# A change to a kernel

A Trainium2 kernel in Tile for eight cores. Each change is traced through the code before it is run; then its result is given, and at the end why.

## The inputs

From the reference program:

~~~python
D_MODEL = 1024
BATCH = 1
SEQ = 256
DEPTH = 2
CONV_DIM = 512
CONV_WIDTH = 31
SB_HEADS = 8
SB_HEAD_DIM = 64
SB_DIM = SB_HEADS * SB_HEAD_DIM
SB_BLOCK = 128
GLA_HEADS = 4
GLA_DK = 128
GLA_DV = 128
GLA_KDIM = GLA_HEADS * GLA_DK
GLA_VDIM = GLA_HEADS * GLA_DV
GLA_GATE_RANK = 16
GLA_GATE_TAU = 16.0
GLA_CHUNK = 64
N_BRANCH = 3
IN_SIZES = (2 * CONV_DIM, 3 * SB_DIM, GLA_KDIM, GLA_KDIM, GLA_VDIM, GLA_VDIM, GLA_GATE_RANK, N_BRANCH * D_MODEL)
IN_COLS = 2 * CONV_DIM + 3 * SB_DIM + 2 * GLA_KDIM + 2 * GLA_VDIM + GLA_GATE_RANK + N_BRANCH * D_MODEL
D_FF = 2816
N_EXPERTS = 8
TOP_K = 2
D_FF_EXPERT = 3584
N_ADA = 6
EPS = 1e-6
kernel_name = 'hybrid_gated_conv_stickbreak_gla_moe'
_drawn_inputs = setup_float32
def setup_float32(seed: int = 0) -> dict:
    key = jax.random.key(0)
    ks = iter(jax.random.split(key, 40))
    def nrm(shape, scale):
        return jax.random.normal(next(ks), shape, jnp.float32) * scale
    def gain(shape):
        return 1.0 + nrm(shape, 0.02)
    L = DEPTH
    ND = (DEPTH + 1) // 2
    NM = DEPTH // 2
    return {
        'x': nrm((BATCH, SEQ, D_MODEL), 1.0),
        'c': nrm((BATCH, D_MODEL), 1.0),
        'ada_w': nrm((L, D_MODEL, N_ADA * D_MODEL), 0.5 * D_MODEL ** -0.5),
        'ada_b': nrm((L, N_ADA * D_MODEL), 0.02),
        'mix_pre_g': gain((L, D_MODEL)),
        'mix_post_g': gain((L, D_MODEL)),
        'ffn_pre_g': gain((L, D_MODEL)),
        'ffn_post_g': gain((L, D_MODEL)),
        'w_in': nrm((L, D_MODEL, IN_COLS), D_MODEL ** -0.5),
        'gla_a2': nrm((L, GLA_GATE_RANK, GLA_KDIM), GLA_GATE_RANK ** -0.5),
        'gla_a_b': nrm((L, GLA_KDIM), 0.02),
        'conv_dw': nrm((L, CONV_WIDTH, CONV_DIM), CONV_WIDTH ** -0.5),
        'conv_dw_b': nrm((L, CONV_DIM), 0.02),
        'conv_ln_g': gain((L, CONV_DIM)),
        'conv_ln_b': nrm((L, CONV_DIM), 0.02),
        'gla_norm_g': gain((L, GLA_VDIM)),
        'w_conv_out': nrm((L, CONV_DIM, D_MODEL), CONV_DIM ** -0.5),
        'w_sb_out': nrm((L, SB_DIM, D_MODEL), SB_DIM ** -0.5),
        'w_gla_out': nrm((L, GLA_VDIM, D_MODEL), GLA_VDIM ** -0.5),
        'w_o': nrm((L, D_MODEL, D_MODEL), D_MODEL ** -0.5),
        'ffn_w_gate': nrm((ND, D_MODEL, D_FF), D_MODEL ** -0.5),
        'ffn_w_up': nrm((ND, D_MODEL, D_FF), D_MODEL ** -0.5),
        'ffn_w_down': nrm((ND, D_FF, D_MODEL), D_FF ** -0.5),
        'router_w': nrm((NM, D_MODEL, N_EXPERTS), D_MODEL ** -0.5),
        'moe_w_gate': nrm((NM, N_EXPERTS, D_MODEL, D_FF_EXPERT), D_MODEL ** -0.5),
        'moe_w_up': nrm((NM, N_EXPERTS, D_MODEL, D_FF_EXPERT), D_MODEL ** -0.5),
        'moe_w_down': nrm((NM, N_EXPERTS, D_FF_EXPERT, D_MODEL), D_FF_EXPERT ** -0.5),
    }
def setup_float32(seed=0):
    import zlib
    import numpy as np
    out = dict(_drawn_inputs(seed))
    spreads = {}
    factors = {'mix_post_g': 2.83,
     'ffn_post_g': 4.062,
     'gla_a_b': 8.0,
     'conv_dw_b': 4.358,
     'conv_ln_g': 3.386,
     'gla_norm_g': 8.0}
    for name, (base, spread) in spreads.items():
        noise = np.random.default_rng([zlib.crc32(name.encode()), seed]).standard_normal(out[name].shape)
        drawn = base * np.exp(spread * noise) if base else spread * noise
        out[name] = __import__('jax').numpy.asarray(drawn.astype(out[name].dtype))
    for name, factor in factors.items():
        out[name] = (out[name] * factor).astype(out[name].dtype)
    return out
def setup_inputs():
    return {k: jnp.asarray(v).astype(jnp.bfloat16) for k, v in setup_float32(0).items()}
~~~

## The kernel

This version passes the check below. Parts that the changes do not touch are left out, as marked.

~~~python
from concourse import mybir
import concourse.bass as bass
F32 = mybir.dt.float32
BF = mybir.dt.bfloat16
H16 = mybir.dt.float16
AF = mybir.ActivationFunctionType
OP = mybir.AluOpType
AXL = mybir.AxisListType
AX = ("core_a", "core_b", "hbm")
HD = ("core_a", "core_b")
G8 = [list(range(8))]
EPS = 1e-6
# ... lines 13 to 40 left out
def kernel(tc, ins, outs):
    nc = tc.nc
    V, A, P, PE = nc.vector, nc.scalar, nc.gpsimd, nc.tensor
# ... lines 44 to 52 left out
    wk = wk_cm.__enter__()
    def ps(name, dt=F32, w=512):
        return psp.tile([128, w], dt, name=name, tag="bank")
# ... lines 56 to 59 left out
    def after(r, *qs):
        for q in qs:
            tc.add_manual_dep(r.ins, q.ins.name, dep, reason="order")
        return r
    def busy(n, r):
        pw = ps("warm")
        for _ in range(n):
            r = after(PE.matmul(pw[:, 0:256], lhsT=idh[:], rhs=iof[:].rearrange("p a s -> p (a s)"), start=True, stop=True), r)
        return r
    def ACT(o, i, f, **kw):
        r = A.activation(o, i, f, **kw)
        if f in (AF.Exp, AF.Ln, AF.Tanh) and phase[0] is not None:
            tc.add_manual_dep(r.ins, phase[0].ins.name, dep, reason="table phase")
            phase[1].append(r)
        return r
    def set_phase(nm):
        p = A.preload_act_table_set(nm)
# ... lines 77 to 79 left out
    def sigmoid(o, x):
        V.tensor_scalar_max(o, x, -80.0)
        ACT(o, o, AF.Exp, scale=-1.0)
        ACT(o, o, AF.Ln, bias=1.0)
        ACT(o, o, AF.Exp, scale=-1.0)
# ... lines 85 to 88 left out
    def rsqrt(o, i, eps, scale=1.0):
        ACT(o, i, AF.Ln, bias=eps, scale=scale)
        ACT(o, o, AF.Exp, scale=-0.5)
# ... lines 92 to 97 left out
    onesf = cst.tile([128, 128], F32, name="onesf")
    V.memset(onesf[:], 1.0)
# ... lines 100 to 102 left out
    P.affine_select(out=idf[:], in_=onesf[:], pattern=[[-1, 128]], compare_op=OP.is_equal, fill=0.0, base=0, channel_multiplier=1)
    idb = cst.tile([128, 128], BF, name="idb")
    V.tensor_copy(idb[:], idf[:])
    idh = cst.tile([128, 128], H16, name="idh")
    V.tensor_copy(idh[:], idf[:])
    msk = cst.tile([128, 128], F32, name="msk")
    P.affine_select(out=msk[:], in_=onesf[:], pattern=[[1, 128]], compare_op=OP.is_gt, fill=0.0, base=0, channel_multiplier=-1)
    mneg = cst.tile([128, 128], BF, name="mneg")
    V.tensor_scalar(mneg[:], msk[:], 30000.0, -30000.0, OP.mult, OP.add)
# ... lines 112 to 118 left out
    P.affine_select(out=mg[:], in_=onesf[:], pattern=[[1, 128]], compare_op=OP.is_ge, fill=0.0, base=0, channel_multiplier=-1)
# ... lines 120 to 133 left out
    selt = cst.tile([16, 128], F32, name="selt")
    V.tensor_copy(selt[:], pst[0:16, 0:128])
# ... lines 136 to 170 left out
    flight, budget, gate, lastmm = [], [6.0], [None], [None]
    sync_dep = mybir.DependencyInfo(mybir.DependencyClass.Sync, mybir.DependencyReason.DATA)
    def LD(out, in_):
        r = nc.sync.dma_start(out=out, in_=in_)
        if gate[0] is not None:
            tc.add_manual_dep(r.ins, gate[0].ins.name, sync_dep, reason="load window")
        if phase[0] is not None:
# ... lines 178 to 189 left out
    def block(kind):
        if kind == "a":
            return wp.tile([128, 7168], BF, name="blka", tag="blka", bufs=5)
        return wp.tile([128, 5120], BF, name="blkb", tag="blkb", bufs=4)
    def part(b, o, *dims):
        n = 1
        for q in dims:
            n *= q
        v = b[:, o:o + n]
        if len(dims) == 2:
            return v.rearrange("p (a f) -> p a f", a=dims[0])
        return v.rearrange("p (a c f) -> p a c f", a=dims[0], c=dims[1])
    def load_ada(l):
        adaw[l] = part(block("a"), 0, 8, 768)
# ... lines 204 to 207 left out
    def load_mixer(l):
# ... lines 209 to 211 left out
        d["a"], d["b"] = block("a"), block("b")
        d["na"] = d["nb"] = 0
        def mk(nm, shape):
# ... lines 215 to 221 left out
            return part(d[w], d["n" + w] - n, *shape[1:])
        d["mk"] = mk
        d["ag"] = mk("wag", [128, 8, 128])
        LD(d["ag"][:, :, 0:64], dyn(w, 0, 64, 64))
        LD(d["ag"][:, :, 64:128], dyn(w, 512, 64, 64))
    def load_mixer_lr(l):
        w, d, mk = ins["w_in"][l], W[l], W[l]["mk"]
        d["lr"] = mk("wlr", [128, 8, 80])
        LD(d["lr"][:, :, 0:64], dyn(w, 4096, 64, 64))
        LD(d["lr"][:, :, 64:80], w[:, 4608:4624].rearrange("(k p) f -> p k f", p=128))
    def load_mixer_k(l):
        w, d, hd, mk = ins["w_in"][l], W[l], pid // 2, W[l]["mk"]
        d["gk"] = mk("wgk", [128, 8, 128])
        LD(d["gk"][:], w[:, bass.ds(hd * 128 + 3072, 128)].rearrange("(k p) f -> p k f", p=128))
        d["gq"] = mk("wgq", [128, 8, 128])
        LD(d["gq"][:], w[:, bass.ds(hd * 128 + 2560, 128)].rearrange("(k p) f -> p k f", p=128))
        d["qk"] = mk("wqk", [128, 8, 128])
        LD(d["qk"][:, :, 0:64], dyn(w, 1024, 64, 64))
        LD(d["qk"][:, :, 64:128], dyn(w, 1536, 64, 64))
    def load_mixer_v(l):
        w, d, hd, mk = ins["w_in"][l], W[l], pid // 2, W[l]["mk"]
        d["v"] = mk("wv", [128, 8, 192])
        LD(d["v"][:, :, 0:64], dyn(w, 2048, 64, 64))
        LD(d["v"][:, :, 64:128], dyn(w, 3584, 64, 64))
        oth = hd * 256 + 64 - pid * 64
        LD(d["v"][:, :, 128:192], w[:, bass.ds(nc.snap(oth + 3584, min_val=3584, max_val=4032), 64)].rearrange("(k p) f -> p k f", p=128))
    def load_gates(l, cs=(0, 1, 2)):
        w, d = ins["w_in"][l], W[l]
        if 0 in cs:
            d["gt"] = d["mk"]("wgt", [128, 8, 3, 128])
        for c in cs:
            LD(d["gt"][:, :, c, :], dyn(w, 4624 + 1024 * c, 128, 128))
    def load_outs(l):
        d = W[l]
        d["co"] = d["mk"]("wco", [128, 8, 128])
        src = ins["w_conv_out"][l].rearrange("(r c) f -> c r f", c=64)
        LD(d["co"][0:64], src)
        LD(d["co"][64:128], src)
        d["sg"] = d["mk"]("wsg", [128, 8, 128])
        LD(d["sg"][0:64], ins["w_sb_out"][l].rearrange("(r c) f -> c r f", c=64))
        LD(d["sg"][64:128], ins["w_gla_out"][l].rearrange("(r c) f -> c r f", c=64))
        d["o"] = d["mk"]("wo", [128, 8, 128])
        LD(d["o"][:], ins["w_o"][l].rearrange("(k p) f -> p k f", p=128))
    def load_ffn(n):
        d = W[0]
        if n == "gate":
            d["fa"] = block("a")
        if n != "down":
            d[n] = part(d["fa"], 2816 * (n == "up"), 8, 352)
            LD(d[n][:], ins["ffn_w_" + n][0].rearrange("(k p) f -> p k f", p=128))
            return
        d["down"] = part(block("b"), 0, 3, 1024)
        wd = ins["ffn_w_down"][0]
        LD(d["down"][:, 0:2, :], wd[0:256].rearrange("(k p) f -> p k f", p=128))
        LD(d["down"][0:96, 2, :], wd[256:352])
    MOE = []
    def load_gu(e, b=None, halves=(0, 1)):
        if 0 in halves:
            gu = part(block("a") if b is None else b, 0, 8, 896)
        else:
            gu = GU[e]
        one = e if isinstance(e, int) else bass.ds(e, 1)
        flat = lambda w: w if isinstance(e, int) else w.rearrange("o k f -> (o k) f")
        sg = flat(ins["moe_w_gate"][0, one]).rearrange("(k p) f -> p k f", p=128)
        su = flat(ins["moe_w_up"][0, one]).rearrange("(k p) f -> p k f", p=128)
        for h in halves:
            ks = slice(4 * h, 4 * h + 4)
            LD(gu[:, ks, 0:448], sg[:, ks, :])
            LD(gu[:, ks, 448:512], su[:, ks, 384:448])
            LD(gu[:, ks, 512:896], su[:, ks, 0:384])
        if isinstance(e, int):
# ... lines 293 to 304 stand in the diff
            DN[e] = dn
        return dn
    GU, DN = [None] * 8, [None] * 8
    load_ada(0)
    small_loads()
    load_mixer(0)
    load_mixer_lr(0)
    load_mixer_k(0)
    load_mixer_v(0)
    load_gates(0)
    load_outs(0)
    vec = cst.tile([128, 84], F32, name="vec")
    prt = ps("rowsA_ps", BF, 128)
    PE.transpose(prt[:, 0:20], rowsA[:], idb[0:20, 0:20])
    V.tensor_copy(vec[:, 64:84], prt[:, 0:20])
    cT = vec[:, 64:72]
    ce = cst.tile([128, 8], F32, name="ce")
    ce_i = ACT(ce[:], cT, AF.Exp, scale=-1.0)
    cond = cst.tile([128, 8], F32, name="cond")
    sig_mul(cond[:], ce[:], cT)
    chl = cst.tile([128, 8, 2], H16, name="chl")
    V.tensor_copy(chl[:, :, 0], cond[:])
    chl_i = V.tensor_tensor(chl[:, :, 1], cond[:], chl[:, :, 0], OP.subtract)
    def gather(ev, mine, pattern, kind="repeat"):
        with tc.collective(replica_groups=G8, shared_outs=[ev], sems=1) as cc:
            (r,) = cc.sems
            inc = cc.remote_dma_broadcast_einops(ev, mine, remote_sem=r, **{kind: pattern})
            cc.wait_inc(r, inc, acquire=[ev])
    def gather2(ev, mine, pattern, kind="repeat"):
        with tc.collective(replica_groups=G8, shared_outs=list(ev), sems=len(ev)) as cc:
            inc = [cc.remote_dma_broadcast_einops(e, m, remote_sem=q, **{kind: pattern}) for e, m, q in zip(ev, mine, cc.sems)]
            for e, i, q in zip(ev, inc, cc.sems):
                cc.wait_inc(q, i, acquire=[e])
    a2f = cst.tile([16, 2, 128], F32, name="a2f")
    def late_vectors():
        V.tensor_copy(rows2[0:70, 64:128], rows2[0:70, 0:64])
        prt2 = ps("rows2_ps", BF, 128)
        PE.transpose(prt2[:, 0:70], rows2[0:70, :], idb[0:70, 0:70])
        PE.transpose(prt2[:, 70:72], rows3[:], idb[0:2, 0:2])
        vec2 = cst.tile([128, 72], F32, name="vec2")
        V.tensor_copy(vec2[:], prt2[:, 0:72])
        hvec2 = cst.tile([128, 72], F32, name="hvec2")
        hv_i.append(V.tensor_scalar_mul(hvec2[:], vec2[:], 0.5))
        gng = cst.tile([128, 2], F32, name="gng")
        V.tensor_scalar_mul(gng[:], vec2[:, 68:70], 0.5 * float(128 ** 0.5))
        after(V.tensor_copy(a2f[:], a2b[:]), hv_i[0])
        return vec2, hvec2, gng
    hv_i = []
    ADA0, late, hc_i = [], [None], [None]
    MOD = [None, None]
    def ada(l):
        pm = ps(f"ada_ps{l}")
        for j in range(6):
            for k in range(8):
                PE.matmul(pm[:, 2 * j:2 * j + 2], lhsT=adaw[l][:, k, 128 * j:128 * j + 128], rhs=chl[:, k, :], start=(k == 0), stop=(k == 7))
        m0 = wk.tile([128, 6], F32, name=f"m0_{l}")
        V.reduce_sum(m0[:], pm[:, 0:12].rearrange("p (j t) -> p j t", t=2), axis=AXL.X)
        V.tensor_add(m0[:], m0[:], vec[:, 72 + 6 * l:78 + 6 * l])
        mod = cst.tile([128, 8, 6], F32, name=f"mod{l}")
        gather(mod[:], m0[:], "R p f -> S p R f")
        MOD[l] = mod
    def modulations(l):
        later = []
        m = MOD[l][:].rearrange("p r f -> p (r f)")
        d = {}
        d["shm"] = m[:, 0:8]
        d["shf"] = m[:, 24:32]
        g = lambda i: vec[:, 16 * i + 8 * l:16 * i + 8 * l + 8]
        for nm, sc, gi in (("am", 8, 0), ("af", 32, 2)):
            t = cst.tile([128, 8], F32, name=f"{nm}{l}")
            ADA0.append(V.scalar_tensor_tensor(t[:], m[:, sc:sc + 8], 1.0, g(gi), OP.add, OP.mult))
# ... lines 376 to 389 left out
    vec2, hvec2, gng = late_vectors()
# ... lines 391 to 401 left out
    after(ACT(xq[:, 0, :], xt[:, 0, :], AF.Square, accum_out=ss[:, 0:1]), ce_i)
    r = V.scalar_tensor_tensor(xq[:, 1, :], xt[:, 1, :], 1.0, xt[:, 1, :], OP.mult, OP.mult, accum_out=ss[:, 1:2])
    after(r, chl_i, hv_i[0])
# ... lines 405 to 410 left out
    hT = wk.tile([128, 2, 8, 4, 32], H16, name="hT", tag="hT", bufs=2)
# ... lines 412 to 417 left out
    PE.matmul(prs[:, 0:256], lhsT=onesf[:], rhs=rsd[:].rearrange("p j t -> p (j t)"), start=True, stop=True)
    rsb = wk.tile([128, 256], F32, name="rsb", tag="t1k", bufs=14)
    A.copy(rsb[:], prs[:, 0:256])
# ... lines 421 to 424 left out
    A.copy(X[:], pxo[:, 0:256].rearrange("p (k t) -> p k t", k=8))
    mod_i = modulations(0)
    for k in range(8):
        o, i = hT[:, k // 4, :, k % 4, :], xT[:, k, :].rearrange("p (r t) -> p r t", r=8)
        if k % 3 == 1:
            ACT(o, i, AF.Identity, scale=MOD[0]["am"][:, k:k + 1], bias=MOD[0]["shm"][:, k:k + 1])
        else:
            r = V.tensor_scalar(o, i, MOD[0]["am"][:, k:k + 1], MOD[0]["shm"][:, k:k + 1], OP.mult, OP.add)
            if k == 6:
                for q in mod_i:
                    after(q, r)
    def sub_norm(y, gp, a32, sh, l, nm):
# ... lines 437 to 440 left out
        def total(dst, a, b):
            return PE.matmul(dst[:, 0:32 * (b - a)], lhsT=onesf[:], rhs=sr[:, a:b].rearrange("p i t -> p (i t)"), start=True, stop=True)
        r = P.tensor_tensor(v[:, 3], X[:], X[:], OP.mult)
        if nm != "f0":
            tc.add_manual_dep(r.ins, hc_i[0].ins.name, dep, reason="behind the rows")
# ... lines 446 to 450 left out
        after(fold(4, 3, slice(0, 8)), late[0])
        total(pX, 4, 5)
        sX = wk.tile([128, 32], F32, name="sX", tag="sX")
        A.copy(sX[:], pX[:, 0:32])
# ... lines 455 to 458 left out
        for i, yp in enumerate(y):
# ... lines 460 to 465 left out
            if len(y) == 1:
                after(f, r)
            else:
                after(r, f)
            PE.matmul(pn[:, 0:32], lhsT=onesf[:], rhs=sr[:, i], start=(i == 0), stop=(i == len(y) - 1))
# ... lines 471 to 478 left out
        ACT(lg[:], pn[:, 0:32], AF.Ln, bias=epst[:, 1:2])
        ACT(rs[:], lg[:], AF.Exp, scale=-0.5)
        ACT(rq[:], lg[:], AF.Exp, scale=-1.0)
# ... lines 482 to 484 left out
        V.tensor_tensor(s2[:], pA[:, 32:64], rs[:], OP.mult)
        V.tensor_tensor(s3[:], s3[:], sX[:], OP.add)
        V.tensor_tensor(s2[:], s2[:], s3[:], OP.add)
        s3_i = V.tensor_scalar_max(s2[:], s2[:], 0.0)
        rs2 = wk.tile([128, 32], F32, name="rs2", tag="rs", bufs=2)
        rsqrt(rs2[:], s2[:], epst[:, 1:2])
        P.tensor_tensor(xa[:], xa[:], bc_mid(rs[:], 8), OP.mult)
        P.tensor_tensor(yg[:], yg[:], bc_mid(rs[:], 8), OP.mult)
        P.tensor_tensor(X[:], X[:], yg[:], OP.add)
        after(V.tensor_tensor(xa[:], xa[:], Xa[:], OP.add), s3_i)
        ho = cst.tile([128, 256], H16, name="ho", tag="ho", bufs=2)
        hv = ho[:].rearrange("p (k t) -> p k t", k=8)
        for q in (slice(0, 4), slice(4, 8)):
            V.tensor_tensor(xa[:, q], xa[:, q], bc_mid(rs2[:], 4), OP.mult)
            gate[0] = V.tensor_tensor(hv[:, q], xa[:, q], bc_last(sh[:, q], 32), OP.add)
        if nm != "m1":
            return None, ho
        h32 = cst.tile([128, 8, 32], F32, name="h32", tag="h32")
        V.tensor_tensor(h32[:], xa[:], bc_last(sh, 32), OP.add)
        return h32, ho
    def gather_h(hp):
        ho = hp[1]
        hh = wk.tile([128, 2, 8, 4, 32], H16, name="hT", tag="hT", bufs=2)
        gather2([hh[:, i].rearrange("p r k t -> p r (k t)") for i in range(2)], [ho[:, 128 * i:128 * i + 128] for i in range(2)], "R p f -> S p R f")
        return hh
    def mixer(l, hT):
        d = W[l]
        def proj(name, wt, M):
            pt = ps(name)
            pv = pt[0:M, 0:256].rearrange("p (r t) -> p r t", r=8)
            for k in range(8):
                lastmm[0] = PE.matmul(pv, lhsT=wt[:, k, :], rhs=hT[:, k // 4, :, k % 4, :], start=(k == 0), stop=(k == 7))
            return pt
        def wt(nm, shape, dt=F32, bufs=1):
            n = 1
            for q in shape[1:]:
                n *= q
            sh = {"hc": "pt", "me": "pr2"}.get(nm)
            if sh:
                return wk.tile(shape, dt, name=nm, tag=sh)
            if dt == F32 and n <= 256:
                return wk.tile(shape, dt, name=nm, tag="t1k", bufs=14)
            return wk.tile(shape, dt, name=nm, tag=nm, bufs=bufs)
        set_phase("exp_and_others")
        plr = proj(f"plr{l}", d["lr"], 80)
        if l:
            load_gu(1)
            load_dn(0, (0,))
        glr = wt("glr", [16, 256])
        A.copy(glr[:], plr[64:80, 0:256])
        tl = wt("tl", [64, 256])
        ACT(tl[:], plr[0:64, 0:256], AF.Tanh, scale=0.5)
        pag = proj(f"pag{l}", d["ag"], 128)
        tg = wt("tg", [64, 256])
        ACT(tg[:], pag[64:128, 0:256], AF.Tanh, scale=0.5)
        set_phase("natural_log_exp_and_others")
        Y = wt("Y", [128, 158], H16)
        V.memset(Y[0:64, 0:30], 0.0)
        V.scalar_tensor_tensor(Y[0:64, 30:158], tg[:, 0:128], 1.0, pag[0:64, 0:128], OP.add, OP.mult)
        V.scalar_tensor_tensor(Y[64:128, 0:158], tg[:, 98:256], 1.0, pag[0:64, 98:256], OP.add, OP.mult)
        pa = ps(f"pa{l}")
        PE.matmul(pa[:, 0:256], lhsT=a2f[:, l, :], rhs=glr[:], start=True, stop=True)
        gb = vec2[:, 70 + l:71 + l]
        gs = wt("gs", [128, 256])
        V.tensor_scalar(gs[:], pa[:, 0:256], gb, 0.0, OP.add, OP.min)
        gab = wt("gab", [128, 256])
        ACT(gab[:], pa[:, 0:256], AF.Abs, bias=gb)
        ACT(gab[:], gab[:], AF.Exp, scale=-1.0)
        ACT(gab[:], gab[:], AF.Ln, bias=1.0)
        V.tensor_tensor(gs[:], gs[:], gab[:], OP.subtract)
# ... lines 555 to 561 stand in the diff
        qT = wt("qT", [64, 256], H16)
        A.mul(qT[:], pqk[0:64, 0:256], 0.125)
        kT = wt("kT", [64, 256], H16)
        V.tensor_copy(kT[:], pqk[64:128, 0:256])
        sgg = wt("sgg", [64, 256])
        V.scalar_tensor_tensor(sgg[:], tl[:], 1.0, plr[0:64, 0:256], OP.add, OP.mult)
        pc = ps(f"pc{l}")
        for j in range(31):
            PE.matmul(pc[:, 0:128], lhsT=DG[l][:, j, :], rhs=Y[:, j:j + 128], start=(j == 0), stop=(j == 30))
        c1 = wt("c1", [128, 2, 128])
# ... lines 572 to 577 stand in the diff
        zz(pz, True)
        PE.matmul(pz[:, 256:384], lhsT=kT[:, 128:256], rhs=qT[:, 128:256], start=True, stop=True)
        pgk = proj(f"pgk{l}", d["gk"], 128)
        ki = wt("ki", [128, 256])
        V.tensor_tensor(ki[:], pgk[:, 0:256], ebn[:], OP.mult)
        ke = wt("ke", [128, 4, 64])
        dec = ebp[:].rearrange("p (n c) -> p n c", n=4)[:, :, 63]
        V.tensor_tensor(ke[:], ki[:].rearrange("p (n c) -> p n c", n=4), bc_last(dec, 64), OP.mult)
        pst = ps(f"pst{l}")
        PE.matmul(pst[0:2, 0:256], lhsT=sel[:], rhs=c1[:].rearrange("p a t -> p (a t)"), start=True, stop=True)
        st = wt("st", [2, 256])
        r = V.tensor_copy(st[:], pst[0:2, 0:256])
        gate[0] = r
        if l == 0:
            load_ada(1)
            load_ffn("down")
            load_ffn("gate")
        else:
            load_dn(0, (1,))
            load_gu(2)
            load_gu(3, halves=(0,))
        ste = wt("ste", [16, 256])
        gather(ste[:], st[:], "R p f -> S (R p) f")
        za = wt("za", [128, 384])
        after(ACT(za[:], pz[:, 0:384], AF.Abs), c1_i)
        ACT(za[:], za[:], AF.Exp, scale=-1.0)
        ACT(za[:], za[:], AF.Ln, bias=1.0)
        pgq = proj(f"pgq{l}", d["gq"], 128)
        pkt = ps(f"pkt{l}")
        kef = ke[:].rearrange("p n c -> p (n c)")
        PE.transpose(pkt[:, 0:128], kef[:, 0:128], idf[:])
        PE.transpose(pkt[0:64, 128:256], kef[:, 128:192], idf[:])
        qd = wt("qd", [128, 256])
        V.scalar_tensor_tensor(qd[:], pgq[:, 0:256], float(128 ** -0.5), ebp[:], OP.mult, OP.mult)
        ket = wt("ket", [128, 2, 128])
        A.copy(ket[:, 0, :], pkt[:, 0:128])
        A.copy(ket[0:64, 1, :], pkt[0:64, 128:256])
        nl = wt("nl", [128, 3, 128], H16)
        nlf = nl[:].rearrange("p a t -> p (a t)")
        V.scalar_tensor_tensor(nlf, pz[:, 0:384], 0.0, za[:], OP.max, OP.add)
        for a in (0, 2):
            V.tensor_tensor(nl[:, a, :], nl[:, a, :], msk[:], OP.mult)
        pay = wt("pay", [128, 384], H16)
        hc = wt("hc", [128, 8, 256], H16)
        for j in range(2):
            for i in range(2):
                hc_i[0] = P.tensor_copy(hc[:, 4 * i:4 * i + 4, 128 * j:128 * j + 128].rearrange("p k (r t) -> p k r t", r=4), hT[:, i, 4 * j:4 * j + 4].rearrange("p r k t -> p k r t"))
        psc = ps(f"psc{l}")
        for j in range(2):
# ... lines 627 to 640 stand in the diff
        ACT(msq[:], pb[:, 0:128], AF.Square, scale=1.0 / 512)
# ... lines 642 to 655 stand in the diff
        pds = [pda[:, 0:128], pdb[:, 0:128], pda[:, 128:256]]
        for n in range(3):
            p0 = 64 * (n % 2)
            PE.matmul(pds[n], lhsT=ket[p0:p0 + 64, n // 2, :], rhs=vs[p0:p0 + 64, n // 2, 64:192], start=True, stop=True)
        for n in range(3):
            s = wt(f"S{n}", [128, 128])
            if n == 0:
                V.tensor_copy(s[:], pds[0])
            else:
                S_i = V.scalar_tensor_tensor(s[:], S[-1][:], ebp[:, 64 * n + 63:64 * n + 64], pds[n], OP.mult, OP.add)
            S.append(s)
        pp = ps(f"pp{l}")
        zz(pp, False)
        PE.matmul(pp[:, 0:128], lhsT=idb[:], rhs=mneg[:], start=False, stop=False)
        PE.matmul(pp[:, 0:256], lhsT=nuh[:], rhs=nlf[:, 0:256], start=False, stop=False)
        PE.matmul(pp[:, 128:256], lhsT=noh[:], rhs=nlf[:, 256:384], start=False, stop=True)
        pp2 = ps(f"pp2{l}")
# ... lines 673 to 684 stand in the diff
        osq = wt("osq", [128, 256])
        ors = wt("ors", [64, 256])
        ot = wt("ot", [64, 256])
        po = [ps(f"po{l}{j}") for j in range(2)]
        for j in range(2):
# ... lines 690 to 722 stand in the diff
        pyb, pyg = [[ps(f"{n}{l}{h}") for h in range(2)] for n in ("pyb", "pyg")]
        for r in range(8):
            fl = dict(start=(r == 0), stop=(r == 7))
            PE.matmul(pc0[:, 0:128], lhsT=d["co"][0:64, r, :], rhs=evc[0:64, r, :], **fl)
            PE.matmul(pc1[:, 0:128], lhsT=d["co"][64:128, r, :], rhs=evc[64:128, r, :], **fl)
        ma = wt("ma", [128, 256])
        V.scalar_tensor_tensor(ma[:, 0:128], eg3[0][:, 0:128], 1.0, pc0[:, 0:128], OP.add, OP.mult)
        V.scalar_tensor_tensor(ma[:, 128:256], eg3[0][:, 128:256], 1.0, pc1[:, 0:128], OP.add, OP.mult)
        mb = wt("mb", [128, 256])
        mc = wt("mc", [128, 256])
        m16 = wt("m16", [128, 256], H16)
        for h in range(2):
            cs = slice(128 * h, 128 * h + 128)
            for r in range(8):
                fl = dict(start=(r == 0), stop=(r == 7))
                PE.matmul(pyb[h][:, 0:128], lhsT=d["sg"][0:64, r, :], rhs=ev[0:64, h, r, :], **fl)
                r_ = PE.matmul(pyg[h][:, 0:128], lhsT=d["sg"][64:128, r, :], rhs=ev[64:128, h, r, :], **fl)
            V.scalar_tensor_tensor(mb[:, cs], eg3[1][:, cs], 1.0, pyb[h][:, 0:128], OP.add, OP.mult)
            V.scalar_tensor_tensor(mc[:, cs], eg3[2][:, cs], 1.0, pyg[h][:, 0:128], OP.add, OP.mult)
            V.tensor_add(mb[:, cs], mb[:, cs], ma[:, cs])
            late[0] = V.tensor_add(m16[:, cs], mb[:, cs], mc[:, cs])
# ... lines 744 to 755 stand in the diff
            for r in range(8):
                lastmm[0] = PE.matmul(py[i][:, 0:128], lhsT=d["o"][:, r, :], rhs=me[:, i, r, :], start=(r == 0), stop=(r == 7))
            gate[0] = A.mul(yo[:, 4 * i:4 * i + 4, :], py[i][:, 0:128].rearrange("p (s t) -> p s t", s=4), 0.5)
        ye = wt("ye", [128, 8, 32])
        gather(ye[:], yo[:], "R p S f -> S p R f", kind="rearrange")
        if l == 0:
            load_mixer_lr(1)
            load_mixer_k(1)
        else:
            load_gu(3, halves=(1,))
            load_gu(4, halves=(0,))
            load_dn(2, (0,))
        return ye
    def evac(pt, banks):
        for k in range(8):
            src = banks[k // 2][:, 256 * (k % 2):256 * (k % 2) + 256].rearrange("p (s t) -> p s t", s=8)
            if k % 2:
                gate[0] = V.tensor_scalar_mul(pt[:, :, k, :], src, 0.5)
            else:
                A.mul(pt[:, :, k, :], src, 0.5)
    def exchange(pt, nm):
        pr = wk.tile([128, 2, 8, 128], H16, name="pr", tag="pr2")
        last = lastmm[0]
        gather2([pr[:, i] for i in range(2)], [pt[:, :, 4 * i:4 * i + 4, :].rearrange("p s k t -> p s (k t)") for i in range(2)], "R p S f -> S p R f", kind="rearrange")
        acc = [ps(f"acc_{nm}{i}") for i in range(2)]
        for _ in range(10):
            PE.matmul(acc[0][:, 0:256], lhsT=idh[:], rhs=pt[:, 7], start=True, stop=True)
        for i in range(2):
            for r in range(8):
                lastmm[0] = PE.matmul(acc[i][:, 0:128], lhsT=idh[:], rhs=pr[:, i, r, :], start=(r == 0), stop=(r == 7))
        lastmm[0] = last
        return [a[:, 0:128].rearrange("p (k t) -> p k t", k=4) for a in acc]
    def ffn(hT):
        d = W[0]
        set_phase("exp_and_others")
        act = wk.tile([128, 3, 256], H16, name="act", tag="hs", bufs=2)
        for i, M in enumerate((128, 128, 96)):
            pg, pu = ps(f"fg{i}"), ps(f"fu{i}")
            for pt, wn in ((pg, "gate"), (pu, "up")):
                pv = pt[0:M, 0:256].rearrange("p (r t) -> p r t", r=8)
                for k in range(8):
                    lastmm[0] = PE.matmul(pv, lhsT=d[wn][:, k, 128 * i:128 * i + M], rhs=hT[:, k // 4, :, k % 4, :], start=(k == 0), stop=(k == 7))
            if i == 0:
                load_mixer_v(1)
                load_gates(1)
                load_outs(1)
            e = wk.tile([128, 256], F32, name="fe", tag="th", bufs=2)
            ACT(e[0:M], pg[0:M, 0:256], AF.Tanh, scale=0.5)
            V.scalar_tensor_tensor(e[0:M], e[0:M], 1.0, pg[0:M, 0:256], OP.add, OP.mult)
            late[0] = V.tensor_tensor(act[0:M, i, :], e[0:M], pu[0:M, 0:256], OP.mult)
        banks = [ps(f"fd{b}") for b in range(4)]
        for m in range(8):
            dst = banks[m // 2][:, 256 * (m % 2):256 * (m % 2) + 256]
            for i, M in enumerate((128, 128, 96)):
                lastmm[0] = PE.matmul(dst, lhsT=d["down"][0:M, i, 128 * m:128 * m + 128], rhs=act[0:M, i, :], start=(i == 0), stop=(i == 2))
        pt = wk.tile([128, 8, 8, 32], H16, name="pt", tag="pt", bufs=1)
        evac(pt, banks)
        modulations(1)
        set_phase("natural_log_exp_and_others")
        load_gu(0)
        return exchange(pt, "ffn")
    def route(hl, ho, idle):
        hv = ho[:].rearrange("p (k t) -> p k t", k=8)
        pl = ps("pl")
        for k in range(8):
            PE.matmul(pl[0:32, 0:8], lhsT=hv[:, k, :], rhs=rwb[:, k, :], start=(k == 0), stop=False)
        for k in range(8):
            r = PE.matmul(pl[0:32, 0:8], lhsT=hl[:, k, :], rhs=rwb[:, k, :], start=False, stop=(k == 7))
        idle(r)
# ... lines 825 to 829 left out
        ACT(ex[:], pl[0:32, 0:8], AF.Exp, bias=nm1[:])
        cmb = wk.tile([32, 8], F32, name="cmb")
        den = wk.tile([32, 1], F32, name="den")
        gate[0] = V.scalar_tensor_tensor(cmb[:], pl[0:32, 0:8], mx[:, 1:2], ex[:], OP.is_ge, OP.mult, accum_out=den[:])
# ... lines 834 to 840 left out
        gather(call[:], ct[:], "R p f -> S p R f")
        return call, ct_i
    def token_rows(ho, nm, tag):
        hr = wk.tile([32, 1024], H16, name=nm, tag=tag, bufs=1 + (tag == "th"))
        pr_ = [ps(f"{nm}_ps{i}", H16, 1024) for i in range(2)]
        for k in range(8):
            PE.transpose(pr_[k // 4][0:32, 128 * (k % 4):128 * (k % 4) + 128], ho[:, 32 * k:32 * k + 32], idh[:])
        A.copy(hr[:, 0:512], pr_[0][0:32, 0:512])
        lastmm[0] = V.tensor_copy(hr[:, 512:1024], pr_[1][0:32, 0:512])
        return hr
    def share_rows(hr, nm):
        htok = wk.tile([128, 2, 1024], H16, name=nm, tag="hT", bufs=2)
        with tc.collective(replica_groups=G8, shared_outs=[htok[:]], sems=1) as cc:
            (r,) = cc.sems
            inc = 0
            for j in range(2):
                inc += cc.remote_dma_broadcast_einops(htok[:, j, :], hr[16 * j:16 * j + 16, :], remote_sem=r, repeat="R p f -> S (R p) f")
            cc.wait_inc(r, inc, acquire=[htok[:]])
        return htok
    def moe(h32, ho):
        ET = mybir.EngineType
        INR = "counts are clamped to 1..128, and the offsets are sums of counts of 512 places"
# ... lines 863 to 873 left out
        def zero(r, *ts):
            for t in ts:
                after(PE.matmul(t[:], lhsT=zer[:, 0:128], rhs=zer[:], start=True, stop=True), r)
        call, ct_i = route(hl, ho, lambda r: zero(r, *pgs, *pus))
        def behind(r):
            tc.add_manual_dep(r.ins, ct_i.ins.name, dep, reason="behind the routing")
        xh = wk.tile([128, 256], H16, name="xh")
        behind(V.tensor_copy(xh[:], X[:].rearrange("p k t -> p (k t)")))
# ... lines 882 to 884 left out
        behind(V.tensor_scalar_mul(gow[:], MOD[1]["gf"][:, bass.ds(pid, 1)], 1.0 / 32))
# ... lines 886 to 890 left out
        PE.matmul(pgp[:, 0:128], lhsT=onesf[:], rhs=gdi[:], start=True, stop=True)
        gpr = wk.tile([128, 128], F32, name="gpr")
        A.copy(gpr[:], pgp[:, 0:128])
# ... lines 894 to 898 left out
        gate[0] = xr_i
        load_gu(4, halves=(1,))
        load_dn(2, (1,))
        load_dn(3)
        load_gu(5, wk.tile([128, 7168], BF, name="gu5", tag="gu5"))
# ... lines 904 to 906 left out
        A.copy(rk[:], prk[0:8, 0:256])
        cum = wk.tile([8, 256], F32, name="cum")
        V.tensor_tensor_scan(cum[:], onesf[0:8, 0:1].broadcast_to([8, 256]), mk_[:], 0.0, OP.mult, OP.add)
# ... lines 910 to 920 left out
        V.tensor_scalar(nn[:, 1:2], cum[:, 255:256], -128.0, 0.0, OP.add, OP.max)
        pof = ps("pof")
        PE.matmul(pof[0:8, 0:2], lhsT=msk[0:8, 0:8], rhs=nn[:], start=True, stop=True)
        PE.matmul(pof[0:8, 2:3], lhsT=onesf[0:8, 0:8], rhs=nn[:, 0:1], start=True, stop=True)
        ofs = wk.tile([8, 4], F32, name="ofs")
        V.tensor_copy(ofs[:, 0:3], pof[0:8, 0:3])
        V.tensor_tensor(ofs[:, 1:2], ofs[:, 1:2], ofs[:, 2:3], OP.add)
# ... lines 928 to 930 left out
        PE.matmul(pin[0:1, 24:25], lhsT=nn[:, 1:2], rhs=onesf[0:8, 0:1], start=True, stop=True)
# ... lines 932 to 939 left out
        P.tensor_tensor(gs_[:], gs_[:], cum[:], OP.add)
# ... lines 941 to 952 left out
        def make_G(e, b):
            for j in range(2):
                r = V.tensor_scalar(G[:, j, e, :], iof[:, b, :], posT[:, 8 * j + e:8 * j + e + 1], None, OP.is_equal)
                if e:
                    tc.add_manual_dep(r.ins, ints_i.ins.name, dep, reason="behind the counts")
        def pick(e, phs, dyn_):
            hs = wk.tile([128, 8, 128], BF, name="hs", tag="hs", bufs=2)
            for h in range(2):
                ph = phs[h]
                for k in range(4):
                    for j in range(2):
                        c0 = 512 * h + 128 * k
                        lastmm[0] = mm(ph[:, 128 * k:128 * k + 128], htok[:, j, c0:c0 + 128], G[:, j, e, :], e, dyn_, start=(j == 0), stop=(j == 1))
                dst = hs[:, 4 * h:4 * h + 4, :].rearrange("p k s -> p (k s)")
                A.copy(dst, ph[:])
            return hs
        def gate_up(e, gu, hs, pg, pu, dyn_):
# ... lines 970 to 974 left out
            ACT(th[:], pg[:], AF.Tanh, scale=0.5)
            V.scalar_tensor_tensor(th[:], th[:], 1.0, pg[:], OP.add, OP.mult)
# ... lines 977 to 980 left out
        def down(e, dn, act, pds, off, dyn_):
            for h in range(2):
                pd = pds[h]
                for m in range(4):
                    c0 = 512 * h + 128 * m
                    for i in range(4):
                        mm(pd[:, 128 * m:128 * m + 128], dn[:, i, c0:c0 + 128], act[:, i, :], e, dyn_, start=(i == 0), stop=(i == 3))
# ... lines 988 to 991 left out
                else:
                    A.copy(dst, src)
# ... lines 994 to 1005 left out
        _, cnt = nc.values_load_multi_w_load_instructions(ints[:, 16:24], engines=[ET.PE], min_val=1, max_val=128, skip_runtime_bounds_check_because=INR)
# ... lines 1007 to 1013 left out
        for e in range(8):
            act = gate_up(e, GU[e], hs, pgs[e % 2], pus[e % 2], True)
            if e < 2:
                budget[0] = 30.0
                load_dn(e + 4)
# ... lines 1019 to 1022 left out
            if e == 1:
                _, off = nc.values_load_multi_w_load_instructions(ints[:, 0:8], engines=[ET.Activation, ET.DVE], min_val=0, max_val=512, skip_runtime_bounds_check_because=INR)
            if prev is not None:
                down(e - 1, DN[e - 1], prev, pds, off[e - 1], True)
                if e in (3, 4):
                    load_dn(e + 3)
            if e == 6:
                for c in range(4):
                    dst = (pgs if c < 2 else pus)[0]
                    after(PE.matmul(dst[:, 256 * (c % 2):256 * (c % 2) + 256], lhsT=onesh[:], rhs=r4[:, c, :], start=True, stop=True), lastmm[0])
                for c in range(2):
                    A.copy(bc[:, c, :], (pgs, pus)[c][0][:])
            if e == 7:
                for b in range(4):
# ... lines 1037 to 1039 left out
                    P.tensor_tensor(Sc[:, b, :], Sc[:, b, :], s2_[:], OP.add)
# ... lines 1041 to 1043 left out
        down(7, DN[7], prev, pds, off[7], True)
        over = nc.values_load(ints[:, 24:25], min_val=0, max_val=256)
        ph = phase[0]
        phase[0] = gate[0] = None
        with tc.If(over > 0):
            with tc.For_i(0, 8) as ei:
                _, off1 = nc.values_load_multi_w_load_instructions(ints[:, bass.ds(ei + 8, 1)], engines=[ET.Activation, ET.DVE], min_val=0, max_val=512, skip_runtime_bounds_check_because=INR)
                gu, dn = load_gu(ei), load_dn(ei)
# ... lines 1052 to 1055 left out
                down(0, dn, act, [ps("od0"), ps("od1")], off1[0], False)
# ... lines 1057 to 1061 left out
        for _ in range(6):
            PE.matmul(pyo[0][:], lhsT=zer[:, 0:128], rhs=zer[:], start=True, stop=True)
        with tc.collective(replica_groups=G8, shared_outs=[recv[:]], sems=2) as cc:
            inc = [cc.remote_dma_broadcast_einops(recv[:, i], ys[:, :, 256 * i:256 * i + 256], remote_sem=cc.sems[i], rearrange="R p S f -> S p R f") for i in range(2)]
            for i in range(2):
                cc.wait_inc(cc.sems[i], inc[i], acquire=[recv[:, i]])
        for i in range(2):
            for b in range(2 * i, 2 * i + 2):
                for r in range(8):
                    PE.matmul(pyt[i][:, 128 * (b % 2):128 * (b % 2) + 128], lhsT=recv[:, i, r, 128 * (b % 2):128 * (b % 2) + 128], rhs=idh[:], start=(r == 0), stop=(r == 7))
            A.mul(yt[:, 2 * i:2 * i + 2, :].rearrange("p b f -> p (b f)"), pyt[i][:, 0:256], 0.5)
# ... lines 1073 to 1078 left out
        for j in range(2):
            A.activation(junk[:, j], pyo[j][:, 0:128], AF.Square, scale=1.0 / 32, accum_out=mine[:, 128 + j:129 + j])
# ... lines 1081 to 1083 left out
        gather(fe[:, 0:8, :], mine[:], "R p f -> S p R f")
# ... lines 1085 to 1091 left out
        for j in range(2):
            fv = fe[:, 0:8, 64 * j:64 * j + 64].bitcast(H16)
            if j:
                A.mul(fo1[:], fv, s2[:, j:j + 1])
                V.tensor_tensor(fo[:, j], fo1[:], xv[:, j], OP.add)
            else:
                V.scalar_tensor_tensor(fo[:, j], fv, s2[:, j:j + 1], xv[:, j], OP.mult, OP.add)
            (nc.scalar if j else nc.sync).dma_start(out=ov_[j], in_=fo[:, j].rearrange("p r f -> p (r f)"))
    y = mixer(0, hT)
# ... lines 1101 to 1111 left out
    wk = mo_cm.__enter__()
# ... lines 1113 to 1115 left out
~~~

## The check

Each version is built for the chip and then run in the instruction-level simulator with its race detector on. The run must end, and the outputs must be finite and agree with the reference within bounds. A version can fail by a data race, a semaphore race, a deadlock, NaN or inf, wrong values, a read of memory that it has not written, or a refusal by the build. The simulator fills memory that was never written with NaN and refuses most reads of bytes that still belong to an earlier tile. Tile gives a tile its slot at its first write; tiles of one tag take their slots in the order in which the code first writes them, while other ready work may be reordered; a deadlock over slots is found when the kernel is built.

## Change 1, to the kernel above

~~~diff
--- before.py
+++ after.py
@@ -293,12 +293,12 @@
             GU[e] = gu
         return gu
     def load_dn(e, ps_=(0, 1)):
-        dn = part(block("b"), 0, 4, 1024) if 0 in ps_ else DN[e]
+        dn = part(block("b"), 0, 4, 1024) if not isinstance(e, int) or DN[e] is None else DN[e]
         wd = ins["moe_w_down"][0, e] if isinstance(e, int) else ins["moe_w_down"][0, bass.ds(e, 1)].rearrange("o k f -> (o k) f")
         if 0 in ps_:
             LD(dn[:, 0:2, :], wd[0:256].rearrange("(k p) f -> p k f", p=128))
+        if 1 in ps_:
             (V if isinstance(e, int) and e in (1, 2) else P).memset(dn[0:64, 3, :], 0.0)
-        if 1 in ps_:
             LD(dn[:, 2, :], wd[256:384])
             LD(dn[64:128, 3, :], wd[384:448])
         if isinstance(e, int):
@@ -555,7 +555,7 @@
         b16 = wt("b16", [128, 256])
         V.tensor_tensor_scan(b16[:], smk[:], gs[:], 0.0, OP.mult, OP.add)
         ebp = wt("ebp", [128, 256])
-        ACT(ebp[:], b16[:], AF.Exp, scale=1.0 / 16)
+        ebp_i = ACT(ebp[:], b16[:], AF.Exp, scale=1.0 / 16)
         ebn = wt("ebn", [128, 256])
         ACT(ebn[:], b16[:], AF.Exp, scale=-1.0 / 16)
         pqk = proj(f"pqk{l}", d["qk"], 128)
@@ -572,6 +572,7 @@
         cb = vec2[:, 62 + l:63 + l]
         ACT(c1[:, 0, :], pc[:, 0:128], AF.Identity, bias=cb)
         c1_i = ACT(c1[:, 1, :], pc[:, 0:128], AF.Square, bias=cb)
+        after(ebp_i, c1_i)
         pz = ps(f"pz{l}")
         def zz(dst, stop):
             PE.matmul(dst[:, 0:256], lhsT=kT[:, 0:128], rhs=qT[:], start=True, stop=stop)
@@ -627,14 +628,17 @@
             PE.matmul(psc[:, 128 * j:128 * j + 128], lhsT=ki[:, 128 * j:128 * j + 128], rhs=qd[:, 128 * j:128 * j + 128], start=True, stop=True)
         sc = wt("sc", [128, 2, 128])
         V.tensor_tensor(sc[:], psc[:, 0:256].rearrange("p (j c) -> p j c", j=2), bc_mid(mg[:], 2), OP.mult)
-        pvv = ps(f"pvv{l}")
+        pvv = [ps(f"pvv{l}{j}") for j in range(2)]
+        vs = wt("vs", [128, 2, 192])
+        pb = ps(f"pb{l}")
         for j in range(2):
             for k in range(8):
-                PE.matmul(pvv[:, 192 * j:192 * j + 192], lhsT=hc[:, k, 128 * j:128 * j + 128], rhs=d["v"][:, k, :], start=(k == 0), stop=(k == 7))
-        vs = wt("vs", [128, 2, 192])
-        A.copy(vs[:], pvv[:, 0:384].rearrange("p (j f) -> p j f", j=2))
-        pb = ps(f"pb{l}")
-        PE.matmul(pb[:, 0:256], lhsT=selt[:], rhs=ste[:], start=True, stop=True)
+                r = PE.matmul(pvv[j][:, 0:192], lhsT=hc[:, k, 128 * j:128 * j + 128], rhs=d["v"][:, k, :], start=(k == 0), stop=(k == 7))
+                if j and not k:
+                    after(r, pb_i)
+            A.copy(vs[:, j, :], pvv[j][:, 0:192])
+            if not j:
+                pb_i = after(PE.matmul(pb[:, 0:256], lhsT=selt[:], rhs=ste[:], start=True, stop=True), r)
         dd = wt("dd", [128, 128])
         V.scalar_tensor_tensor(dd[:], pb[:, 0:128], -1.0 / 512, c1[:, 0, :], OP.mult, OP.add)
         msq = wt("msq", [128, 128])
@@ -642,14 +646,21 @@
         V.scalar_tensor_tensor(msq[:], pb[:, 128:256], 1.0 / 512, msq[:], OP.mult, OP.subtract)
         V.tensor_scalar_max(msq[:], msq[:], 0.0)
         rsqrt(msq[:], msq[:], epst[:, 0:1])
-        V.tensor_tensor(dd[:], dd[:], msq[:], OP.mult)
+        V.scalar_tensor_tensor(dd[:], dd[:], vec2[:, 64 + l:65 + l], msq[:], OP.mult, OP.mult)
+        le = wt("le", [128, 128])
+        le_i = V.tensor_scalar(le[:], dd[:], vec2[:, 66 + l:67 + l], -80.0, OP.add, OP.max)
+        ACT(le[:], le[:], AF.Exp, scale=-1.0)
+        ACT(le[:], le[:], AF.Ln, bias=1.0)
+        ACT(le[:], le[:], AF.Exp, scale=-1.0)
         pgs_ = [None] * 3
-        def gate_mm(c, ks=range(8)):
+        def gate_mm(c, ks=range(8), behind=None):
             if 0 in ks:
                 pgs_[c] = ps(f"pg{l}{c}")
             pv = pgs_[c][:, 0:256].rearrange("p (r t) -> p r t", r=8)
             for k in ks:
-                PE.matmul(pv, lhsT=d["gt"][:, k, c, :], rhs=hT[:, k // 4, :, k % 4, :], start=(k == 0), stop=(k == 7))
+                r = PE.matmul(pv, lhsT=d["gt"][:, k, c, :], rhs=hT[:, k // 4, :, k % 4, :], start=(k == 0), stop=(k == 7))
+                if behind is not None:
+                    after(r, behind)
         gate_mm(0, range(3))
         S = []
         pda, pdb = ps(f"pda{l}"), ps(f"pdb{l}")
@@ -673,12 +684,6 @@
         PE.matmul(pp2[:, 0:128], lhsT=kT[:, 128:256], rhs=qT[:, 128:256], start=True, stop=False)
         PE.matmul(pp2[:, 0:128], lhsT=idb[:], rhs=mneg[:], start=False, stop=False)
         PE.matmul(pp2[:, 0:128], lhsT=nuh[:], rhs=nlf[:, 256:384], start=False, stop=True)
-        le = wt("le", [128, 128])
-        V.tensor_scalar(dd[:], dd[:], vec2[:, 64 + l:65 + l], vec2[:, 66 + l:67 + l], OP.mult, OP.add)
-        after(V.tensor_scalar_max(le[:], dd[:], -80.0), S_i)
-        ACT(le[:], le[:], AF.Exp, scale=-1.0)
-        ACT(le[:], le[:], AF.Ln, bias=1.0)
-        ACT(le[:], le[:], AF.Exp, scale=-1.0)
         att = wt("att", [128, 384], H16)
         ACT(att[:, 0:256], pp[:, 0:256], AF.Exp)
         ACT(att[:, 256:384], pp2[:, 0:128], AF.Exp)
@@ -690,33 +695,33 @@
             PE.matmul(po[j][:, 0:128], lhsT=vs[:, j, 64:192], rhs=sc[:, j, :], start=True, stop=False)
         for n in range(1, 4):
             c0 = 64 * (n % 2)
-            PE.matmul(po[n // 2][:, c0:c0 + 64], lhsT=S[n - 1][:], rhs=qd[:, 64 * n:64 * n + 64], start=False, stop=(n % 2 == 1))
+            po_i = PE.matmul(po[n // 2][:, c0:c0 + 64], lhsT=S[n - 1][:], rhs=qd[:, 64 * n:64 * n + 64], start=False, stop=(n % 2 == 1))
         vsb = wt("vsb", [128, 2, 64], H16)
         V.tensor_copy(vsb[:], vs[:, :, 0:64])
         pso = ps(f"pso{l}")
-        PE.matmul(pso[0:64, 0:256], lhsT=vsb[:, 0, :], rhs=att[:, 0:256], start=True, stop=False)
+        after(PE.matmul(pso[0:64, 0:256], lhsT=vsb[:, 0, :], rhs=att[:, 0:256], start=True, stop=False), po_i)
         PE.matmul(pso[0:64, 128:256], lhsT=vsb[:, 1, :], rhs=att[:, 256:384], start=False, stop=True)
-        V.tensor_copy(pay[0:64, 0:256], pso[0:64, 0:256])
+        r = after(V.scalar_tensor_tensor(pay[:, 256:384], dd[:], vec2[:, 66 + l:67 + l], le[:], OP.add, OP.mult), S_i)
+        after(V.tensor_copy(pay[0:64, 0:256], pso[0:64, 0:256]), r)
         for j in range(2):
             cs = slice(128 * j, 128 * j + 128)
             ACT(osq[:, cs], po[j][:, 0:128], AF.Square)
             pon = ps(f"pon{l}{j}")
-            PE.matmul(pon[0:64, 0:128], lhsT=onesf[:, 0:64], rhs=osq[:, cs], start=True, stop=True)
+            pon_i = PE.matmul(pon[0:64, 0:128], lhsT=onesf[:, 0:64], rhs=osq[:, cs], start=True, stop=True)
             V.scalar_tensor_tensor(ot[:, cs], po[j][0:64, 0:128], gng[0:64, l:l + 1], sgg[:, cs], OP.mult, OP.mult)
             rsqrt(ors[:, cs], pon[0:64, 0:128], epst[0:64, 2:3])
             gate[0] = V.tensor_tensor(pay[64:128, cs], ot[:, cs], ors[:, cs], OP.mult)
-        V.tensor_tensor(pay[:, 256:384], le[:], dd[:], OP.mult)
         evc = wk.tile([128, 8, 128], H16, name="evc", tag="evc")
         ev = wk.tile([128, 2, 8, 128], H16, name="ev", tag="ev")
         gather2([evc[:], ev[:, 0], ev[:, 1]], [pay[:, 256:384], pay[:, 0:128], pay[:, 128:256]], "R p f -> S p R f")
         if l == 0:
             load_ffn("up")
         else:
-            load_dn(1, (0,))
+            load_dn(1, (1,))
         set_phase("exp_and_others")
         eg3 = [wt(f"eg{c}", [128, 256]) for c in range(3)]
         for c in range(3):
-            gate_mm(c, range(0 if c else 3, 8))
+            gate_mm(c, range(0 if c else 3, 8), pon_i)
             ACT(eg3[c][:], pgs_[c][:, 0:256], AF.Tanh, scale=0.5)
         set_phase("natural_log_exp_and_others")
         pc0, pc1 = ps(f"pc0{l}"), ps(f"pc1{l}")
@@ -744,12 +749,14 @@
         me = wt("me", [128, 2, 8, 128], H16)
         py = [ps(f"py{l}{i}") for i in range(2)]
         busy(8, r_)
-        for _ in range(10):
-            gate[0] = PE.matmul(py[0][:, 0:256], lhsT=idh[:], rhs=m16[:], start=True, stop=True)
+        for q in range(10):
+            r_ = PE.matmul(py[0][:, 0:256], lhsT=idh[:], rhs=m16[:], start=True, stop=True)
+            if not q:
+                gate[0] = r_
         if l == 0:
             load_mixer(1)
         else:
-            load_dn(1, (1,))
+            load_dn(1, (0,))
         gather2([me[:, i] for i in range(2)], [m16[:, 128 * i:128 * i + 128] for i in range(2)], "R p f -> S p R f")
         yo = wt("yo", [128, 8, 32])
         for i in range(2):
~~~

### Trace

1. The hunks, in order.
 - `load_dn`: block "b" is taken when `DN[e]` is None or `e` is dynamic; the memset of `dn[0:64, 3, :]` moves from part 0 to part 1. Tag `blkb`, 4 slots.
 - `ebp_i` names the Exp that writes `ebp`.
 - `after(ebp_i, c1_i)` is added below the conv activations. Tiles `ebp` and `c1`.
 - `pvv` becomes two PSUM tiles; `vs` is copied per half; the `pb` matmul sits between the halves by two order edges.
 - The layer-norm gain is folded into `dd`; `le` and its sigmoid move up, before the `S` tiles; `gate_mm` gains `behind`.
 - The old `le` lines go.
 - `pso` goes behind `po_i`; the conv payload is written before the `pso` copy; `pon_i` is named; `load_dn(1, (1,))` comes first; gate matmuls go behind `pon_i`.
 - `gate[0]` becomes the first of ten warm matmuls; `load_dn(1, (0,))` follows.

2. `load_dn`. In mixer 1 the calls are `(0,(0,))`, `(0,(1,))`, `(1,(1,))`, `(1,(0,))`, `(2,(0,))`, later `(2,(1,))` and `load_dn(3)`. For e=1 the first call finds `DN[1]` None, takes a block and stores it by `DN[e] = dn`; the second call reuses it. Part 1 writes k=2, k=3 rows 64 to 127, and the memset rows 0 to 63 of k=3; part 0 writes k=0 and 1. All four k are written for each expert. For a dynamic `ei`, `not isinstance(e, int)` is true first, so `DN[ei]` is never indexed. Slot order in `blkb`: W0.b, down, W1.b, DN0, then DN1 over W0.b, whose readers ended in mixer 0; DN2 over down; DN3 over W1.b, whose readers end with mixer 1. No wait there points back. This closes.

3. The edge `after(ebp_i, c1_i)`. The helper runs `tc.add_manual_dep(r.ins, q.ins.name, dep, ...)` for each q. In its other uses, such as `after(r, chl_i, hv_i[0])`, r is made to follow the q. So here the Exp that writes `ebp` must follow the Square that writes `c1[:, 1, :]`. The Exp stands earlier in the code; an edge to a later instruction is not in itself a cycle, since other ready work may be reordered. The passing code has one as well: `after(q, r)` for `mod_i`, where the q were traced before r.

4. Question: does `c1_i` need `ebp` through data? `c1_i` reads `pc` and `cb`. `pc` is the product of `DG[l]` and `Y`; `Y` comes from `tg` and `pag`. None reads `ebp` or `ebn`. On the Tensor engine `pqk` and `pc` use `d["qk"]`, `hT`, `DG` and `Y`. Through data there is no loop.

5. Question: is there a loop through slots? `wt` gives a tile with `dt == F32 and n <= 256` the tag `t1k`, 14 slots. For `ebp`, shape [128, 256], n = 256: tag `t1k`. For `c1`, shape [128, 2, 128], n = 2 * 128 = 256: also `t1k`. The `sh` table names only `hc` and `me`, so neither is diverted. The `t1k` first writes in code order in this stretch are `gs`, `gab`, `b16` (by the scan), `ebp`, `ebn`, `sgg`, `c1`, `ki`.

6. Tiles of one tag are first written in the order in which the code writes them. So the first write of `c1`, whether the Identity into `c1[:, 0, :]` or the Square into `c1[:, 1, :]`, cannot be placed until `ebp` has had its first write. The only first write of `ebp` is `ebp_i`. By the new edge `ebp_i` cannot be placed until `c1_i` has been. `c1_i` needs `c1` to have its slot. The chain is `ebp_i` -> `c1_i` -> slot of `c1` -> first write of `ebp` = `ebp_i`: a cycle. Fourteen slots do not help, because the hold is the order of first writes and not a shortage.

7. Could an earlier write to `ebp` break the cycle? Between `ebp = wt("ebp", ...)` and the Exp there is no other write; the later lines (`ki`, `dec`, `qd`, `S`) only read it or use `ebn`. Could `c1` be written earlier? Its tile call stands directly behind the `pc` loop and the two activations are its first writes. `ebn` and `sgg` are also held behind `ebp` in the same tag. Both layers run this code, so mixer 0 meets it first, with no dependence on timing.

8. `pvv` and `pb`. First writes are in code order `pvv0`, `pb`, `pvv1`; the edges run pvv0 k=7 -> pb -> pvv1 k=0, the same order. `pb` needs `ste`, whose gather starts from `st` and does not need `vs`. Each half is 192 fp32 columns, inside one 512-column bank, which is the limit per matmul output that the Trainium skill's PSUM page states. `vs[:, 0]` and `vs[:, 1]` are both written before `vsb`, `pds` and `po` read them. This closes.

9. The `le` algebra. Old: dd = dd * g + b, le = sigmoid of max(dd, -80), product le * dd. New: `dd` = (dd * g) * msq; `le` = max(dd + b, -80), then the same three activations; payload (dd + b) * le. The same values. `gate_mm` pieces with `behind`: k 0 to 2 of gate 0 run early with start at k=0, and k 3 to 7 behind `pon_i`; `pon_i` reads `osq` and needs no gate bank beyond the one held by `pg0`. The order edges `pso` behind `po_i`, payload behind `S_i` and `pso` copy behind the payload all point to earlier instructions. No loop here.

10. The warm loop: `gate[0]` is the first of ten matmuls, after `busy(8, r_)`; the loads behind it wait for an earlier event than before. `load_dn(1, (0,))` writes k=0 and 1 of the block already taken. No second cycle.

11. Weighing. The only fault found is the cycle of steps 5 and 6: the order edge makes the earlier `t1k` tile wait for a write into a later `t1k` tile. It holds on every schedule and is met when slots are assigned, before anything runs. What remains uncertain is whether the unprinted lines change the sense of the dependency; the uses of `after` with printed arguments agree with the reading taken. The forecast is a deadlock over slots found by the build.

Verdict before the run: it deadlocks (chance of passing: 6 in 100).

### Result

The version deadlocked.

~~~text
concourse.bass_interp.DeadlockException: Deadlock detected!
Core 0, ins I-494, InstActivation from kernel.py::70 deadlocked waiting for instruction I-546, InstActivation from kernel.py::70 to start in instruction I-494
Core 0, ins I-496, InstActivation from kernel.py::70 deadlocked waiting for instruction I-494, InstActivation from kernel.py::70 to start in instruction I-496
Core 0, ins I-511, InstTensorScalarPtr from kernel.py::567 deadlocked waiting for instruction I-496, InstActivation from kernel.py::70 to start in instruction I-511
Core 0, ins I-545, InstActivation from kernel.py::70 deadlocked waiting for instruction I-511, InstTensorScalarPtr from kernel.py::567 to start in instruction I-545
Core 0, ins I-546, InstActivation from kernel.py::70 deadlocked waiting for instruction I-511, InstTensorScalarPtr from kernel.py::567 to start in instruction I-546
Core 0, ins I-560, InstTensorTensor from kernel.py::583 deadlocked waiting for instruction I-496, InstActivation from kernel.py::70 to complete in instruction I-560
Core 0, ins I-560, InstTensorTensor from kernel.py::583 deadlocked waiting for instruction I-545, InstActivation from kernel.py::70 to start in instruction I-560
Core 0, ins I-562, InstTensorTensor from kernel.py::586 deadlocked waiting for instruction I-560, InstTensorTensor from kernel.py::583 to complete in instruction I-562
Core 0, ins I-562, InstTensorTensor from kernel.py::586 deadlocked waiting for inst
~~~

## Trying a fix

Step 6 found this cycle. I-494 is `ebp_i`, waiting for I-546, `c1_i`; I-546 waits through I-511 (`sgg`, line 567) and I-496 (`ebn`) for I-494. The cut message comes from the run. Placing `ebp` after `c1` keeps the edge and makes tag order agree.

~~~diff
--- before.py
+++ after.py
@@ -555,6 +555,4 @@
         b16 = wt("b16", [128, 256])
         V.tensor_tensor_scan(b16[:], smk[:], gs[:], 0.0, OP.mult, OP.add)
-        ebp = wt("ebp", [128, 256])
-        ebp_i = ACT(ebp[:], b16[:], AF.Exp, scale=1.0 / 16)
         ebn = wt("ebn", [128, 256])
         ACT(ebn[:], b16[:], AF.Exp, scale=-1.0 / 16)
@@ -573,4 +571,6 @@
         ACT(c1[:, 0, :], pc[:, 0:128], AF.Identity, bias=cb)
         c1_i = ACT(c1[:, 1, :], pc[:, 0:128], AF.Square, bias=cb)
+        ebp = wt("ebp", [128, 256])
+        ebp_i = ACT(ebp[:], b16[:], AF.Exp, scale=1.0 / 16)
         after(ebp_i, c1_i)
         pz = ps(f"pz{l}")
~~~

The `t1k` order becomes `b16`, `ebn`, `sgg`, `c1`, `ebp`, `ki`, so `ebp_i` waits only for earlier first writes. Its first reader is `dec`, below `ki`. `b16` lives longer, but few of the 14 slots are live there, and no tile is added. The remaining risk is a second fault in the reordered loads, PSUM banks or payload, which this deadlock hid; the printed orders show none. Chance of passing: 85 in 100.

The patched version passed the check.

The pass confirms that moving `ebp` below `c1` cures the fault with the edge kept; no other hunk was tested alone, and the patched version was not run on a chip. `ki` now stands directly behind `ebp` in `t1k`. A tag of its own for `ebp` would also take it out of this order; that was not tried. "comes from the run" is false: the build stops. "waits only for earlier first writes" omits the Square; `dec` is a view, and the multiply into `ke` reads it.

## Why change 1 failed

The stated check keeps the first writes of one tag in code order, and `wt` puts both `ebp` and `c1` in `t1k`. The first write of the earlier tile must therefore not be made to wait for a write into the later one. Before the change no edge joined the Exp and the Square, so the Exp that first writes `ebp` could go ahead of `c1`, as the tag order wants.

On a chip. The build stops while the instructions are being ordered, so no program exists and nothing reaches a chip.

The trace in hindsight. The verdict was right. Steps 5 and 6 decided it, and they hold: the shape rule puts both tiles in one tag, and the edge runs against the order of first writes. Step 7 named `ebn` and `sgg` as held in the same tag. "The same values" in step 9 is true only up to rounding, since the new lines multiply the factors in another order.

Steps 3 and 11 rested on the sense of `dep`, whose definition is left out. The message settles it: the Exp waits for the Square to start. The remaining hunks, judged sound in steps 2 and 8 to 10, also stand in the patched version, which passed as a whole.

To carry over. When an order edge makes an earlier instruction wait for a later one, work out the pool tag of both outputs from the shape rule: if the earlier one is the first write of its tile and the later one writes or reads a tile that comes later under the same tag, the fixed order of first writes closes a cycle however many slots there are.
